# A change to a kernel

A Trainium2 kernel in Tile. Each change is traced through the code before it is run; then its result is given, and at the end why.

## The inputs

From the reference program:

~~~python
D_MODEL = 1024
BATCH = 1
SEQ = 1024
DEPTH = 2
N_MIXERS = 4
GROUP_WIDTH = D_MODEL // N_MIXERS
HEAD_DIM = 64
N_GROUP_HEADS = GROUP_WIDTH // HEAD_DIM
D_FF = 4 * D_MODEL
N_MOD = 6
RMS_EPS = 1e-6
NEG_INF = -1e30
ROPE_THETA = 500000.0
ROPE_DIM = HEAD_DIM // 4
CONV_WIDTH = 3
CMP_BLOCK = 32
CMP_STRIDE = 16
CMP_HIDDEN = 2 * HEAD_DIM
SLC_BLOCK = 64
N_SLC = 16
N_INIT_BLOCKS = 1
N_LOCAL_BLOCKS = 2
FORCE_BONUS = 1e4
WINDOW = 512
Q_BLOCK = 128
N_BRANCH = 3
GLA_DK = HEAD_DIM // 2
GLA_DV = HEAD_DIM
GLA_RANK = 16
GLA_TAU = 16.0
GLA_CHUNK = 64
GMLP_CHUNK = 128
GMLP_DIM = GROUP_WIDTH // N_GROUP_HEADS
SPLIT_SIZES = (
    GROUP_WIDTH, GROUP_WIDTH, GROUP_WIDTH,
    GROUP_WIDTH, 2 * N_BRANCH * HEAD_DIM, N_BRANCH * N_GROUP_HEADS,
    N_GROUP_HEADS * GLA_DK, N_GROUP_HEADS * GLA_DK,
    N_GROUP_HEADS * GLA_DV, N_GROUP_HEADS * GLA_DV, GLA_RANK,
    GROUP_WIDTH, GROUP_WIDTH,
)
D_IN_PROJ = sum(SPLIT_SIZES)
kernel_name = 'hybrid_parallel_group_block'
def setup_inputs(seed: int = 0) -> dict:
    key = jax.random.key(seed)
    ks = jax.random.split(key, 20)
    nrm = lambda k, shape, s: jax.random.normal(k, shape, jnp.float32) * s
    positions = (jax.random.randint(ks[2], (BATCH, 1), 0, SEQ, dtype=jnp.int32)
                 + jnp.arange(SEQ, dtype=jnp.int32)[None, :])
    return {
        'x': nrm(ks[0], (BATCH, SEQ, D_MODEL), 1.0),
        'c': nrm(ks[1], (BATCH, D_MODEL), 1.0),
        'positions': positions,
        'w_in': nrm(ks[3], (DEPTH, D_MODEL, D_IN_PROJ), D_MODEL ** -0.5),
        'conv_w': nrm(ks[4], (DEPTH, CONV_WIDTH, GROUP_WIDTH), CONV_WIDTH ** -0.5),
        'cmp_pos': nrm(ks[5], (DEPTH, 2, CMP_BLOCK, HEAD_DIM), 0.1),
        'cmp_w1': nrm(ks[6], (DEPTH, 2, CMP_BLOCK * HEAD_DIM, CMP_HIDDEN), (CMP_BLOCK * HEAD_DIM) ** -0.5),
        'cmp_w2': nrm(ks[7], (DEPTH, 2, CMP_HIDDEN, HEAD_DIM), CMP_HIDDEN ** -0.5),
        'gla_gate_w2': nrm(ks[8], (DEPTH, GLA_RANK, N_GROUP_HEADS * GLA_DK), GLA_RANK ** -0.5),
        'gla_gate_b': nrm(ks[9], (DEPTH, N_GROUP_HEADS * GLA_DK), 0.1),
        'gmlp_ws': nrm(ks[10], (DEPTH, N_GROUP_HEADS, GMLP_CHUNK, GMLP_CHUNK), 0.5 * GMLP_CHUNK ** -0.5),
        'gmlp_b': 1.0 + nrm(ks[11], (DEPTH, N_GROUP_HEADS, GMLP_CHUNK), 0.1),
        'grp_gain': 1.0 + nrm(ks[12], (DEPTH, D_MODEL), 0.1),
        'w_o': nrm(ks[13], (DEPTH, D_MODEL, D_MODEL), D_MODEL ** -0.5),
        'norm_g': 1.0 + nrm(ks[14], (DEPTH, 4, D_MODEL), 0.1),
        'w_mod': nrm(ks[15], (DEPTH, D_MODEL, N_MOD * D_MODEL), D_MODEL ** -0.5),
        'b_mod': nrm(ks[16], (DEPTH, N_MOD * D_MODEL), 0.02),
        'w_up': nrm(ks[17], (DEPTH, D_MODEL, D_FF), D_MODEL ** -0.5),
        'w_down': nrm(ks[18], (DEPTH, D_FF, D_MODEL), D_FF ** -0.5),
    }
def setup_inputs(seed=0):
    import zlib
    import numpy as np
    out = dict(_drawn_inputs(seed))
    spreads = {}
    factors = {'cmp_pos': 3.356}
    for name, (base, spread) in spreads.items():
        noise = np.random.default_rng([zlib.crc32(name.encode()), seed]).standard_normal(out[name].shape)
        drawn = base * np.exp(spread * noise) if base else spread * noise
        out[name] = __import__('jax').numpy.asarray(drawn.astype(out[name].dtype))
    for name, factor in factors.items():
        out[name] = (out[name] * factor).astype(out[name].dtype)
    return out
~~~

## The kernel

This version passes the check below. Parts that the changes do not touch are left out, as marked.

~~~python
from contextlib import ExitStack
import concourse.bass as bass
import concourse.tile as tile
from concourse import mybir
from concourse._compat import with_exitstack
F32 = mybir.dt.float32
F32R = mybir.dt.float32r
I32 = mybir.dt.int32
AF = mybir.ActivationFunctionType
ALU = mybir.AluOpType
AX = mybir.AxisListType.X
PSUM = bass.MemoryType.PSUM
DRAM = bass.MemoryType.DRAM
DEPTH = 2
T = 512
LATER = {(0, 0): 0, (0, 1): 800, (1, 0): 800, (1, 1): 800}
TT = ("mm", "mm", "t")
NEG = -1e30
EPS = 1e-6
G = 4
NGRP = 32 // G
SHUF = list(range(8, 16)) + list(range(8)) + list(range(16, 32))
TWO_PI = 6.283185307179586
MAGIC = 12582912.0
SIN_C = [1.0 / 6227020800, -1.0 / 39916800, 1.0 / 362880, -1.0 / 5040, 1.0 / 120, -1.0 / 6]
COS_C = [1.0 / 479001600, -1.0 / 3628800, 1.0 / 40320, -1.0 / 720, 1.0 / 24, -1.0 / 2]
# ... lines 27 to 30 left out
def trunk_kernel(ctx, tc, xT, c, pos, freq, sel, w_in, conv_w, cmp_pos, cmp_w1, cmp_w2,
# ... lines 32 to 34 left out
    V, A, P, PE = nc.vector, nc.scalar, nc.gpsimd, nc.tensor
    dma = nc.sync.dma_start
    def pool(name, bufs=1, **k):
        return ctx.enter_context(tc.tile_pool(name=name, bufs=bufs, **k))
    def region(name, side="left"):
        return tc.tile_pool(name=name, bufs=1, reuse_waits="tile", side=side)
    const = pool("const")
    hp = pool("h")
    work = pool("work")
    dram = pool("dram", space=DRAM)
    psum = pool("psum", space=PSUM)
    def ps(tag, shape=(128, 512)):
        return psum.tile(list(shape), F32, name="ps_" + tag, tag=tag,
                         bufs={"mm": 2, "ff": 2, "s": 2, "t": 1, "pv": 1}[tag])
    def nt():
        return work.tile([128, T], F32, name="nt", tag="nt", bufs=3)
    def otile():
        return work.tile([128, T], F32, name="of", tag="of", bufs=6)
    def htile():
        return hp.tile([128, T], F32R, name="h", tag="h", bufs=32)
    A.preload_act_table_set("natural_log_exp_and_others")
    ident = const.tile([128, 128], F32, name="ident")
    ones = const.tile([128, 128], F32, name="ones")
    bones = const.tile([128, 128], F32, name="bones")
    tri = const.tile([128, 128], F32, name="tri")
    cm = const.tile([128, 512], F32, name="cm")
    fm = const.tile([128, 128], F32, name="fm")
    cmpm = const.tile([128, 88], F32, name="cmpm")
    eps = const.tile([128, 1], F32, name="eps")
# ... lines 64 to 79 left out
    par = []
    for l in range(DEPTH):
        d = {}
        for name, shape in (("ng", [128, 4, 8]), ("bmod", [128, 48]), ("conv", [128, 3, 2]),
                            ("pos", [128, 32]), ("gain", [128, 8]), ("mod", [128, 6, 8]),
                            ("A1", [128, 8]), ("G1", [128, 8]), ("A2", [128, 8]), ("G2", [128, 8])):
            d[name] = const.tile(shape, F32, name=f"{name}{l}")
        par.append(d)
    def load_params(l, names):
        src = {"ng": norm_g, "bmod": b_mod, "conv": conv_w, "pos": cmp_pos, "gain": gains}
        for n in names:
            dma(out=par[l][n], in_=src[n][l])
    KS = const.tile([128, 1024], F32R, name="KS")
    KW = const.tile([128, 1024], F32R, name="KW")
    VS = const.tile([128, 8, 128], F32R, name="VS")
    VW = const.tile([128, 8, 128], F32R, name="VW")
    KC = const.tile([128, 2, 64], F32, name="KC")
    VC = const.tile([64, 128], F32R, name="VC")
    conv_halo = const.tile([128, 2, 2], F32, name="conv_halo")
    cmp_halo = const.tile([128, 16], F32, name="cmp_halo")
    st_carry = const.tile([128, 64], F32, name="st_carry")
    V.memset(KC, 0.0)
    def sub(out, a, b):
        V.tensor_tensor(out=out, in0=a, in1=b, op=ALU.subtract)
    def mul(out, a, b, eng=V):
        eng.tensor_tensor(out=out, in0=a, in1=b, op=ALU.mult)
    def add(out, a, b, eng=V):
        eng.tensor_tensor(out=out, in0=a, in1=b, op=ALU.add)
    def stt(out, a, s, b, op0, op1):
        V.scalar_tensor_tensor(out=out, in0=a, scalar=s, in1=b, op0=op0, op1=op1)
    def load(tile, src):
        dma(out=tile, in_=src)
        return tile
    def logsig(out, x, tmp):
        A.activation(tmp, x, AF.Abs)
        A.activation(tmp, tmp, AF.Exp, scale=-1.0)
        A.activation(tmp, tmp, AF.Ln, bias=1.0)
        stt(out, x, 0.0, tmp, ALU.min, ALU.subtract)
    RAWB = {"a": 3, "f": 4, "b": 3}
    HLB = {"a": 4, "f": 6, "b": 4}
    lane_pool = {"a": work}
    def wraw(lane, src, shape):
        raw = lane_pool[lane].tile(shape, F32, name="raw_" + lane, tag="raw_" + lane, bufs=RAWB[lane])
        dma(out=raw, in_=src)
        return raw
    def wtile(lane, shape):
        return lane_pool[lane].tile(shape, F32R, name="w_" + lane, tag="w_" + lane, bufs=HLB[lane])
    def wunit(lane, src, shape):
        raw = wraw(lane, src, shape)
        hi = wtile(lane, shape)
        A.copy(hi, raw)
        lo = wtile(lane, shape)
        sub(lo, raw, hi.bitcast(F32))
        return hi, lo
    def mm3(ps_ap, wh, wl, xh, xl, start, stop):
        PE.matmul(ps_ap, wh, xh, start=start, stop=False)
        PE.matmul(ps_ap, wh, xl, start=False, stop=False)
        PE.matmul(ps_ap, wl, xh, start=False, stop=stop)
    def gemm(ps_ap, lane, src, h, order=(0, 1, 2, 3, 4, 5, 6, 7)):
        for kh in (order[0] // 4, order[4] // 4):
            hi, lo = wunit(lane, src[:, 4 * kh:4 * kh + 4, :], [128, 4, 128])
            for kk in order:
                if kk // 4 == kh:
                    k = kk % 4
                    mm3(ps_ap, hi[:, k, :], lo[:, k, :], h[kk][0], h[kk][1],
                        kk == order[0], kk == order[7])
    def rms_R(tiles, inv_n, pt="t", cs=slice(0, T), mk=nt):
        acc = mk()[:, cs]
        A.activation(acc, tiles[0][:, cs], AF.Square)
        for t in tiles[1:]:
            sq = mk()[:, cs]
            A.activation(sq, t[:, cs], AF.Square)
            add(acc, acc, sq)
        p = ps(pt)[:, cs]
        with tc.high_priority(offset=400):
            PE.matmul(p, ones, acc, start=True, stop=True)
            return rstd(p, inv_n, mk()[:, cs])
    def rstd(p, inv_n, R):
        A.activation(R, p, AF.Ln, bias=eps, scale=inv_n)
        A.activation(R, R, AF.Exp, scale=-0.5)
        return R
    def make_h(xt, R, Ac, shc):
        h = []
        for k in range(8):
            t = nt()
            stt(t, xt[k], Ac[:, k:k + 1], R, ALU.mult, ALU.mult)
            hi, lo = htile(), htile()
            A.activation(hi, t, AF.Identity, bias=shc[:, k:k + 1])
            stt(lo, t, shc[:, k:k + 1], hi.bitcast(F32), ALU.add, ALU.subtract)
            h.append((hi, lo))
        return h
    def group_out(y, pt, gain):
        R = rms_R(y, 1.0 / 256, pt)
        for k in range(2):
            stt(y[k], y[k], gain[:, k:k + 1], R, ALU.mult, ALU.mult)
        return y
    def split(t):
        hi, lo = htile(), htile()
        A.copy(hi, t)
        sub(lo, t, hi.bitcast(F32))
        return hi, lo
    def residual(y, Gc, R, xo, xnew, cs=slice(0, T)):
        for k in range(8):
            yk = y[k][:, cs]
            stt(yk, yk, Gc[:, k:k + 1], R, ALU.mult, ALU.mult)
            add(yk, yk, xo(k)[:, cs])
            dma(out=xnew[:, k, cs], in_=yk)
    def mod_col(l, j, k, mk):
        mp = work.tile([128, 2], F32, name="mp", tag="mp", bufs=4)
        for kh in range(2):
            raw = mk(w_mod[l, 8 * j + k, :, kh * T:kh * T + T], [128, T])
            V.tensor_tensor_reduce(out=raw, in0=raw, in1=cond[kh], scale=1.0, scalar=0.0,
                                   op0=ALU.mult, op1=ALU.add, accum_out=mp[:, kh:kh + 1])
        stt(par[l]["mod"][:, j, k:k + 1], mp[:, 0:1], mp[:, 1:2], par[l]["bmod"][:, 8 * j + k:8 * j + k + 1],
            ALU.add, ALU.add)
    def mod_scale(l, j, ks):
        d = par[l]
        m = d["mod"][:, j, ks]
        if j in (1, 4):
            stt(d["A1" if j == 1 else "A2"][:, ks], m, 1.0, d["ng"][:, 0 if j == 1 else 2, ks],
                ALU.add, ALU.mult)
        if j in (2, 5):
            mul(d["G1" if j == 2 else "G2"][:, ks], m, d["ng"][:, 1 if j == 2 else 3, ks])
    cond = [const.tile([128, T], F32, name=f"cond{hf}") for hf in range(2)]
    def mods_start():
        with region("su") as su:
            def mk(src, shape):
                t = su.tile(shape, F32, name="mw", tag="mw", bufs=12)
                dma(out=t, in_=src)
                return t
            for hf in range(2):
                t1, t2 = (su.tile([128, T], F32, name="ct", tag="ct", bufs=4) for _ in range(2))
                dma(out=cond[hf], in_=c[:, hf * T:hf * T + T].to_broadcast([128, T]))
                logsig(t2, cond[hf], t1)
                A.activation(t2, t2, AF.Exp)
                mul(cond[hf], cond[hf], t2)
            xt = load_x(0)
            load_params(0, ("ng", "bmod"))
            R = rms_R(xt, 1.0 / 1024)
            for k in range(8):
                for j in (0, 1):
                    mod_col(0, j, k, mk)
                mod_scale(0, 1, slice(k, k + 1))
        load_params(0, ("conv", "pos", "gain"))
        load_params(1, ("ng", "bmod", "conv", "pos", "gain"))
        return xt, R
    def mods(l, js):
        def mk(src, shape):
            t = work.tile(shape, F32, name="mr", tag="mr", bufs=2)
            dma(out=t, in_=src)
            return t
        for j in js:
            for k in range(8):
                mod_col(l, j, k, mk)
            mod_scale(l, j, slice(0, 8))
    cosd = dram.tile([2, 128, T], F32, name="cosd")
    sind = dram.tile([2, 128, T], F32, name="sind")
    def rope_tables():
        with region("rp") as rp:
            def tk(n):
                return rp.tile([128, 8, 8], F32, name=n)
            fr = rp.tile([128, 1, 8], F32, name="fr")
            dma(out=fr, in_=freq.unsqueeze(0).to_broadcast([128, 1, 8]))
            sl = rp.tile([17, 256], F32, name="sl")
            dma(out=sl, in_=sel)
            pi = rp.tile([128, 8, 1], I32, name="pi")
            dma(out=pi, in_=pos.unsqueeze(2))
            pf = rp.tile([128, 8, 1], F32, name="pf")
            V.tensor_copy(pf, pi)
            a, n, x2, sn, cs = tk("a"), tk("n"), tk("x2"), tk("sn"), tk("cs")
            mul(a, pf.to_broadcast([128, 8, 8]), fr.to_broadcast([128, 8, 8]))
            V.tensor_scalar(out=n, in0=a, scalar1=1.0 / TWO_PI, scalar2=MAGIC,
                            op0=ALU.mult, op1=ALU.add)
            V.tensor_scalar(out=n, in0=n, scalar1=MAGIC, scalar2=None, op0=ALU.subtract)
            for cc in (C1, C2, C3):
                stt(a, n, -cc, a, ALU.mult, ALU.add)
            V.tensor_scalar(out=a, in0=a, scalar1=0.5, scalar2=None, op0=ALU.mult)
            mul(x2, a, a)
            for p, co in ((sn, SIN_C), (cs, COS_C)):
                V.tensor_scalar(out=p, in0=x2, scalar1=co[0], scalar2=None, op0=ALU.mult)
                for cc in co[1:]:
                    stt(p, p, cc, x2, ALU.add, ALU.mult)
            stt(sn, sn, 1.0, a, ALU.add, ALU.mult)
            V.tensor_scalar(out=cs, in0=cs, scalar1=1.0, scalar2=None, op0=ALU.add)
            sc = rp.tile([128, 8, 17], F32, name="sc")
            stt(sc[:, :, 0:8], sn, 2.0, cs, ALU.mult, ALU.mult)
            stt(n, sn, -2.0, sn, ALU.mult, ALU.mult)
            V.tensor_scalar(out=sc[:, :, 8:16], in0=n, scalar1=1.0, scalar2=None, op0=ALU.add)
            V.memset(sc[:, :, 16:17], 1.0)
            for hf in range(2):
                tp = ps("t", (17, 4, 128))
                for j in range(4):
                    PE.transpose(tp[:, j, :], sc[:, 4 * hf + j, :], ident)
                st = rp.tile([17, T], F32, name="st", bufs=2)
                A.copy(st.rearrange("p (j t) -> p j t", j=4), tp)
                for w, dst in ((0, cosd), (128, sind)):
                    p = ps("s")
                    PE.matmul(p, sl[:, w:w + 128], st, start=True, stop=True)
                    o = rp.tile([128, T], F32, name="o", bufs=4)
                    A.copy(o, p)
                    dma(out=dst[hf], in_=o)
    CONV0, GMLP0, GLA0, NSA0 = 0, 6, 10, 17
    def conv_part(l, hf, h, rg, lane, st_):
        d = par[l]
        y = []
        for k in range(2):
            p = ps("mm")
            gemm(p, lane, w_in[l, CONV0 + 3 * k], h)
            ah = rg.tile([128, T], F32, name="ah", tag="ah", bufs=2)
            A.copy(ah, p)
            p = ps("mm")
            gemm(p, lane, w_in[l, CONV0 + 3 * k + 1], h)
            z = rg.tile([128, T + 2], F32, name="z", tag="z", bufs=2)
            if hf == 0:
                V.memset(z[:, 0:2], 0.0)
            else:
                V.tensor_copy(z[:, 0:2], conv_halo[:, k, :])
            mul(z[:, 2:T + 2], p, ah)
            if hf == 0:
                V.tensor_copy(conv_halo[:, k, :], z[:, T:T + 2])
            yk = otile()
            V.tensor_scalar(out=yk, in0=z[:, 0:T], scalar1=d["conv"][:, 0, k:k + 1], scalar2=None,
                            op0=ALU.mult)
            stt(yk, z[:, 1:T + 1], d["conv"][:, 1, k:k + 1], yk, ALU.mult, ALU.add)
            stt(yk, z[:, 2:T + 2], d["conv"][:, 2, k:k + 1], yk, ALU.mult, ALU.add)
            p = ps("mm")
            gemm(p, lane, w_in[l, CONV0 + 3 * k + 2], h)
            mul(yk, yk, p)
            y.append(yk)
        return group_out(y, st_[1], d["gain"][:, 0:2])
    def gmlp_part(l, hf, h, rg, lane, st_):
        d = par[l]
        wsT = rg.tile([128, 4, 128], F32, name="wsT")
        dma(out=wsT, in_=gmlp_ws[l])
        P.affine_select(out=wsT, in_=wsT, pattern=[[0, 4], [1, 128]], compare_op=ALU.is_ge,
                        fill=0.0, base=0, channel_multiplier=-1)
        bg = rg.tile([128, 2, 128], F32, name="bg")
        for g in range(4):
            r0 = 64 * (g % 2)
            dma(out=bg[r0:r0 + 64, g // 2, :], in_=gmlp_b[l, g:g + 1].to_broadcast([64, 128]))
        us = []
        xms = []
        for k in range(2):
            p = ps("mm")
            gemm(p, lane, w_in[l, GMLP0 + k], h)
            vf = rg.tile([128, T], F32, name="vf", tag="gv", bufs=3)
            A.copy(vf, p)
            vt = ps(st_[1], (128, 8, 64))
            for j in range(4):
                PE.transpose(vt[:, 2 * j:2 * j + 2, :], vf[:, 128 * j:128 * j + 128], ident)
            mean = rg.tile([128, 8, 1], F32, name="mean", bufs=2)
            V.reduce_sum(out=mean, in_=vt, axis=AX)
            V.tensor_scalar(out=mean, in0=mean, scalar1=1.0 / 64, scalar2=None, op0=ALU.mult)
            xm = rg.tile([128, 8, 64], F32, name="xm", tag="gx", bufs=2)
            sub(xm, vt, mean.to_broadcast([128, 8, 64]))
            sq = rg.tile([128, 8, 64], F32, name="sq", tag="gv", bufs=3)
            A.activation(sq, xm, AF.Square)
            var = rg.tile([128, 8, 1], F32, name="var", bufs=2)
            V.reduce_sum(out=var, in_=sq, axis=AX)
            A.activation(var, var, AF.Ln, bias=eps, scale=1.0 / 64)
            A.activation(var, var, AF.Exp, scale=-0.5)
            mul(xm, xm, var.to_broadcast([128, 8, 64]))
            xms.append(xm)
        y = []
        for k in range(2):
            mx = ps(st_[0], (128, 4, 128))
            for j in range(4):
                for g in range(2):
                    PE.matmul(mx[64 * g:64 * g + 64, j, :], xms[k][:, 2 * j + g, :],
                              wsT[:, 2 * k + g, :], start=True, stop=True)
            t2 = otile()
            add(t2.rearrange("p (j t) -> p j t", j=4), mx, bg[:, k:k + 1, :].to_broadcast([128, 4, 128]))
            p = ps("mm")
            gemm(p, lane, w_in[l, GMLP0 + 2 + k], h)
            mul(t2, t2, p)
            y.append(t2)
        return group_out(y, st_[1], d["gain"][:, 6:8])
    def gate_part(l, hf, h, gr, rg, lane):
        p = ps("mm")
        gemm(p, lane, w_in[l, GLA0], h)
        lrT = rg.tile([32, T], F32, name="lrT")
        V.memset(lrT, 1.0)
        A.copy(lrT[0:16], p[0:16])
        gates = gr.tile([128, 4, 12], F32, name="gates")
        gtmp = gr.tile([128, 4, 12], F32, name="gtmp")
        gs = nt()
        A.copy(gs[0:64], p[0:64])
        gp = ps("t", (128, 4, 64))
        for j in range(4):
            PE.transpose(gp[:, j, :], gs[0:64, 128 * j:128 * j + 128], ident[0:64, 0:64])
        logsig(gates, gp[:, :, 32:44], gtmp)
        A.activation(gates, gates, AF.Exp)
        return gates, lrT
    def gla_part(l, hf, h, rg, lane, st_, lrT):
        d = par[l]
        def gt(shape=(128, T)):
            return rg.tile(list(shape), F32, name="g", tag="g", bufs=10)
        def inproj(k):
            p = ps("mm")
            gemm(p, lane, w_in[l, GLA0 + k], h)
            return p
        w2g = rg.tile([17, 128], F32, name="w2g")
        dma(out=w2g[0:16], in_=gla_w2[l])
        dma(out=w2g[16:17], in_=gla_b[l:l + 1])
        z = ps(st_[0], (128, 4, 128))
        for j in range(4):
            PE.matmul(z[:, j, :], lrT[0:17, 128 * j:128 * j + 128], w2g, start=True, stop=True)
        la, tmp = gt((128, 4, 128)), gt((128, 4, 128))
        logsig(la, z, tmp)
        bp = ps(st_[0], (128, 4, 128))
        for j in range(4):
            PE.matmul(bp[:, j, :], la[:, j, :], tri, start=True, stop=True)
        b = gt((128, 8, 64))
        A.copy(b, bp.rearrange("p j t -> p (j t)").rearrange("p (n t) -> p n t", n=8))
        dec = rg.tile([128, 8, 1], F32, name="dec")
        A.activation(dec, b[:, :, 63:64], AF.Exp, scale=1.0 / 16)
        d1 = gt((128, 8, 64))
        sub(d1, b, b[:, :, 32:33].to_broadcast([128, 8, 64]))
        p = inproj(1)
        lq = gt()
        A.activation(lq, p, AF.Copy, scale=32.0 ** -0.5)
# ... lines 401 to 410 left out
        A.activation(k3, k3, AF.Exp, scale=1.0 / 16)
# ... lines 412 to 414 left out
        A.activation(q2, q2, AF.Exp, scale=1.0 / 16)
# ... lines 416 to 440 left out
        st = rg.tile([128, 9, 64], F32, name="st")
# ... lines 442 to 463 left out
        for j in range(4):
# ... lines 465 to 471 left out
            for r in range(2):
                rs = slice(64 * r, 64 * r + 64)
                A.copy(am[rs, :, rs], att[rs, :, rs])
            P.affine_select(out=am, in_=am, pattern=[[0, 4], [1, 128]], compare_op=ALU.is_ge,
                            fill=0.0, base=0, channel_multiplier=-1)
# ... lines 477 to 486 left out
            for k in range(2):
                A.copy(osb[k][:, 128 * j:128 * j + 128], o[:, k, :])
        y = []
        for k in range(2):
            sq = otile()
            A.activation(sq, osb[k], AF.Square)
            p = ps(st_[1])
            PE.matmul(p, bones, sq, start=True, stop=True)
            A.activation(sq, p, AF.Ln, bias=eps, scale=1.0 / 64)
            A.activation(sq, sq, AF.Exp, scale=-0.5)
            mul(sq, sq, osb[k])
            mul(sq, sq, sgs[k])
            y.append(sq)
        return group_out(y, st_[1], d["gain"][:, 4:6])
    def nsa_part(l, hf, h, rg, gates):
        d = par[l]
        ns = 32 * (hf + 1)
        def pt(shape=(128, T)):
            return rg.tile(list(shape), F32, name="p", tag="P", bufs=3)
        def bt(shape=(128, T)):
            return hp.tile(list(shape), F32, name="bp", tag="h", bufs=32)
        def small(shape=(128, 4, 2)):
            return rg.tile(list(shape), F32, name="sm", tag="sm", bufs=16)
        def inproj(k):
            p = ps("mm")
            gemm(p, "a", w_in[l, NSA0 + k], h)
            return p
        w2c = wraw("a", cmp_w2[l], [128, 2, 64])
        p = inproj(0)
        kvt = rg.tile([128, 528], F32, name="kvt")
        if hf == 0:
            V.memset(kvt[:, 0:16], 0.0)
        else:
            V.tensor_copy(kvt[:, 0:16], cmp_halo)
        A.copy(kvt[:, 16:528], p)
        if hf == 0:
            V.tensor_copy(cmp_halo, kvt[:, 512:528])
        cos, sin = (rg.tile([128, T], F32, name="cs", tag="q", bufs=4) for _ in range(2))
        dma(out=cos, in_=cosd[hf])
        dma(out=sin, in_=sind[hf])
        def rope(dst, src):
            sw, u = pt(), pt()
            V.stream_shuffle(out=sw, in_=src, mask=SHUF)
            mul(sw, sw, sin, eng=P)
            mul(u, src, cos, eng=P)
            add(dst, sw, u)
        p = inproj(1)
        ks = pt()
        A.copy(ks, p)
        rope(ks, ks)
        tk = slice(hf * T, hf * T + T)
        V.tensor_copy(KS[0:64, tk], ks[0:64])
        sub(KS[64:128, tk], ks[0:64], KS[0:64, tk].bitcast(F32))
        V.tensor_copy(KW[64:128, tk], ks[64:128])
        sub(KW[0:64, tk], ks[64:128], KW[64:128, tk].bitcast(F32))
        p = inproj(2)
        vf = pt()
        A.copy(vf, p)
        vt = ps("t", (128, 4, 128))
        for j in range(4):
            PE.transpose(vt[:, j, :], vf[:, 128 * j:128 * j + 128], ident)
        js = slice(4 * hf, 4 * hf + 4)
        for dst, c0 in ((VS, 0), (VW, 64)):
            A.copy(dst[:, js, 0:64], vt[:, :, c0:c0 + 64])
            sub(dst[:, js, 64:128], vt[:, :, c0:c0 + 64], dst[:, js, 0:64].bitcast(F32))
        qs = rg.tile([128, 2, T], F32, name="qs")
        qr = rg.tile([128, 2, T], F32, name="qr")
# ... lines 554 to 557 left out
        def compress():
            k4 = kvt.rearrange("p (a m r) -> p a m r", m=8, r=2)
            p4 = d["pos"].rearrange("p (b m r) -> p b m r", b=2, r=2)
            hid = ps("mm", (32, 2, 128))
            for jj in range(2):
                z = rg.tile([128, 16, 32], F32, name="zc", tag="P", bufs=3)
# ... lines 564 to 579 left out
            hp_ = ps("mm", (128, 2, 32))
# ... lines 581 to 584 left out
            kc = ps("mm", (128, 2, 64))
# ... lines 586 to 591 left out
            vc = ps("mm", (128, 64))
# ... lines 593 to 599 left out
        for j in range(4):
            i = 4 * hf + j
            tj = slice(128 * j, 128 * j + 128)
            qh = rg.tile([128, 4, 128], F32R, name="qh", tag="q", bufs=4)
            ql = rg.tile([128, 4, 128], F32R, name="ql", tag="q", bufs=4)
# ... lines 605 to 615 left out
            TG = ("t",) if (l, hf) == (0, 0) else TT
            def attend(cols, kn, vst, last, h0=0, nh=4):
                tt[0] += 1
                tp = ps(TG[tt[0] % len(TG)], (128, nh, 128))
                for hh in range(nh):
                    PE.transpose(tp[0:kn, hh, :], cols(h0 + hh), ident)
                th = wtile("a", [128, nh, 128])
                A.copy(th[0:kn], tp[0:kn])
                tl = wtile("a", [128, nh, 128])
                sub(tl[0:kn], tp[0:kn], th[0:kn].bitcast(F32))
                PE.matmul(pv[:, h0:h0 + nh, :], vst, th[0:kn], start=first[0], stop=False)
                PE.matmul(pv[:, h0:h0 + nh, :], vst, tl[0:kn], start=False, stop=last)
                first[0] = False
            def weights(L, gate, nm=None):
                nh = L.shape[1]
                s = small((128, nh, 2))
# ... lines 632 to 650 left out
            def gate(bi):
                return gates[:, j, :].rearrange("p (h b) -> p h b", b=3)[:, :, bi:bi + 1]
            def branch(bi, KX, VX, pieces, far, h0, nh, last):
                two = far or len(pieces) == 2
                NM, L = small((128, nh, 2)), small((128, nh, 2))
# ... lines 656 to 701 left out
                for pi, (k0, kn) in enumerate(pieces):
                    for kk in range(kn):
                        attend(lambda hh: tiles[pi, hh - h0][:, 128 * kk:128 * kk + 128], 128,
                               VX[:, k0 + kk, :], last and k0 + kk == i, h0, nh)
            if i < 4:
                branch(1, KS, VS, [(0, i + 1)], False, 0, 4, False)
            else:
                branch(1, KS, VS, [(0, 4), (4, i - 3)], False, 0, 4, False)
            branch(2, KW, VW, [(max(0, i - 3), min(i + 1, 4))], i >= 4, 0, 4, False)
            sp = ps("s", (128, 4, 64))
            for k in range(2):
                PE.matmul(sp[:, 2 * k:2 * k + 2, 0:ns], qs[:, k, tj], KC[:, :, 0:ns],
                          start=True, stop=True)
            pc = pt((128, 4, 64))
            add(pc[:, :, 0:ns], sp[:, :, 0:ns], cmpm[:, 56 - 8 * i:56 - 8 * i + ns].unsqueeze(1).to_broadcast([128, 4, ns]))
            V.memset(pc[:, :, 0:1], NEG)
            nm = small((128, 4, 1))
            V.reduce_max(out=nm, in_=pc[:, :, 0:ns], axis=AX, negate=True)
            V.tensor_scalar(out=nm, in0=nm, scalar1=-0.1 * NEG, scalar2=None, op0=ALU.min)
            L = small()
            for hh in range(4):
                A.activation(pc[:, hh, 0:ns], pc[:, hh, 0:ns], AF.Exp, bias=nm[:, hh, :],
                             accum_out=L[:, hh, 0:1])
            V.tensor_scalar(out=L[:, :, 0:1], in0=L[:, :, 0:1], scalar1=1e-30, scalar2=None, op0=ALU.max)
            s = weights(L, gate(0))
            mul(pc[:, :, 0:ns], pc[:, :, 0:ns], s[:, :, 0:1].to_broadcast([128, 4, ns]))
            attend(lambda hh: pc[:, hh, 0:ns], ns, VC[0:ns, :], True)
            for r in range(2):
                yr = yN[64 * r:64 * r + 64, :, tj]
                pr = pv.rearrange("p (k r) t -> p k r t", r=2)[:, :, r, :]
                A.copy(yr, pr[0:64])
                add(yr, pr[64:128], yr)
        return [yN[:, 0, :], yN[:, 1, :]]
    xa = [dram.tile([2, 128, 8, T], F32, name=f"xa{l}") for l in range(DEPTH)]
    xb = dram.tile([2, 128, 8, T], F32, name="xb")
    h2 = {}
    def ytile():
        return work.tile([128, T], F32, name="y", tag="y", bufs=8)
    def norm(l, hf, xt, R=None):
        d = par[l]
        if R is None:
            R = rms_R(xt, 1.0 / 1024)
        return make_h(xt, R, d["A1"], d["mod"][:, 0, :])
    def mix(l, hf, h, between=None):
        d = par[l]
        gain = d["gain"]
        with ExitStack() as es:
            gr = es.enter_context(region("gates"))
            if l == 0 and hf == 0:
                sx = ("ff", "ff", "ff")
                with region("wb", "right") as lane_pool["b"]:
                    with region("gl", "right") as rg:
                        gates, lrT = gate_part(l, hf, h, gr, rg, "a")
                        rope_tables()
                        yn = nsa_part(l, hf, h, es.enter_context(region("ns")), gates)
                        ol = gla_part(l, hf, h, rg, "b", sx, lrT)
                    with region("cv", "right") as rg, region("gm", "right") as rg2:
                        og = gmlp_part(l, hf, h, rg2, "b", sx)
                        oc = conv_part(l, hf, h, rg, "b", sx)
                    mods(0, (2, 3, 4))
                lane_pool["f"] = pool("ff", side="right")
            else:
                sx = ("s", "t", "pv")
                with region("cv") as rg, region("gm") as rg2:
                    oc = conv_part(l, hf, h, rg, "a", sx)
                    og = gmlp_part(l, hf, h, rg2, "a", sx)
                with region("gl") as rg:
                    gates, lrT = gate_part(l, hf, h, gr, rg, "a")
                    ol = gla_part(l, hf, h, rg, "a", sx, lrT)
                yn = nsa_part(l, hf, h, es.enter_context(region("ns")), gates)
            on = group_out(yn, "t", gain[:, 2:4])
            outs = [split(t) for t in oc + og + ol + on]
        res = None
        with region("wo") as rg:
            y = []
            for o in range(8):
                p = ps("mm")
                gemm(p, "a", w_o[l, o], outs, range(8))
                yo = rg.tile([128, T], F32, name="yo", tag="yo", bufs=8)
                A.copy(yo, p)
                y.append(yo)
            if between is not None:
                res = between()
            with tc.high_priority(offset=-LATER[l, hf]):
                R = rms_R(y, 1.0 / 1024)
                residual(y, d["G1"], R,
                         lambda k: load(rg.tile([128, T], F32, name="xo", tag="xo", bufs=4),
                                        (xT[hf] if l == 0 else xb[hf])[:, k, :]), xa[l][hf])
                R = rms_R(y, 1.0 / 1024)
                h2[hf] = make_h(y, R, d["A2"], d["mod"][:, 3, :])
        return res
    def ff(l, hf):
        d = par[l]
        h = h2[hf]
        y = [None] * 8
        hid = {}
        ffp = lane_pool["f"]
        def up(n):
            p = ps("ff")
            gemm(p, "f", w_up[l, n], h)
            r = ffp.tile([128, T], F32, name="r", tag="r", bufs=1)
            A.activation(r, p, AF.Relu)
            A.activation(r, r, AF.Square)
            hi = ffp.tile([128, T], F32R, name="hid", tag="hid", bufs=8)
            A.copy(hi, r)
            lo = ffp.tile([128, T], F32R, name="hid", tag="hid", bufs=8)
            sub(lo, r, hi.bitcast(F32))
            hid[n] = (hi, lo)
        def wlast(n):
            raw = wraw("f", w_down[l, NGRP - 1, n], [128, G, 128])
            hi, lo = (hp.tile([128, G, 128], F32R, name="wl", tag="h", bufs=32) for _ in range(2))
            A.copy(hi, raw)
            sub(lo, raw, hi.bitcast(F32))
            return hi, lo
        def down(g, cs=slice(0, T), ws=None):
            for n in range(8):
                hi, lo = ws[n] if ws else wunit("f", w_down[l, g, n], [128, G, 128])
                p = ps("ff")[:, cs]
                for k in range(G):
                    xh, xl = hid[G * g + k]
                    mm3(p, hi[:, k, :], lo[:, k, :], xh[:, cs], xl[:, cs], k == 0, k == G - 1)
                if g == 0:
                    y[n] = ytile()
                    A.copy(y[n], p)
                else:
                    add(y[n][:, cs], y[n][:, cs], p)
        last = (l, hf) == (DEPTH - 1, 1)
        parts = [slice(0, T // 2), slice(T // 2, T)] if last else [slice(0, T)]
        def spare():
            return hp.tile([128, T], F32, name="sp", tag="h", bufs=32)
        xo = [load(spare(), xa[l][hf][:, k, :]) for k in range(8)] if last else None
        def finish(cs, R):
            residual(y, d["G2"], R,
                     (lambda k: xo[k]) if last else
                     (lambda k: load(ffp.tile([128, T], F32, name="xo", tag="hid", bufs=8), xa[l][hf][:, k, :])),
                     xb[hf] if l + 1 < DEPTH else out[hf], cs)
        for n in range(G):
            up(n)
        for g in range(NGRP):
            if g + 1 < NGRP:
                up(G * g + G)
                down(g)
                for n in range(G * g + G + 1, min(G * g + 2 * G, 32)):
                    up(n)
        ws = [wlast(n) for n in range(8)] if last else None
        for cs in parts:
            down(NGRP - 1, cs, ws)
        Rs = [rms_R(y, 1.0 / 1024, cs=cs, mk=spare if last else nt) for cs in parts]
        for cs, R in zip(parts, Rs):
            finish(cs, R)
        return y
    def load_x(hf):
        xt = []
        for k in range(8):
            t = ytile()
            dma(out=t, in_=xT[hf, :, k, :])
            xt.append(t)
        return xt
    xt, R0 = mods_start()
    h = norm(0, 0, xt, R0)
    xt = load_x(1)
    h = mix(0, 0, h, lambda: norm(0, 1, xt))
    mix(0, 1, h)
    mods(0, (5,))
    mods(1, range(6))
    xt = ff(0, 0)
    h = norm(1, 0, xt)
    mix(1, 0, h)
    xt = ff(0, 1)
    h = norm(1, 1, xt)
    mix(1, 1, h)
    ff(1, 0)
    ff(1, 1)
def _columns():
    o = dict(a_h=0, a_b=256, a_c=512, q=768, k_cmp=1024, v_cmp=1088, k_slc=1152, v_slc=1216,
             k_win=1280, v_win=1344, n_g=1408, l_q=1420, l_k=1548, l_v=1676, l_g=1932,
             l_lr=2188, m_u=2204, m_v=2460)
    ch = []
# ... lines 880 to 898 left out
def _lay(inputs):
    import numpy as np
    g = {k: np.asarray(v) for k, v in inputs.items()}
    D = DEPTH
# ... lines 903 to 935 left out
def kernel(**inputs):
# ... lines 937 to 943 left out
    for name, a in _lay(inputs).items():
        a = _np.ascontiguousarray(a)
        arrays[f"in_{name}_dram"] = a
        args.append(nc.dram_tensor(f"in_{name}_dram", a.shape, _mybir.dt.from_np(a.dtype), kind="ExternalInput").ap())
    args.append(nc.dram_tensor("out_0_dram", (2, 128, 8, 512), F32, kind="ExternalOutput").ap())
# ... lines 949 to 954 left out
~~~

## The check

Each version is built for the chip and then run in the instruction-level simulator with its race detector on. The run must end, and the outputs must be finite and agree with the reference within bounds. A version can fail by a data race, a semaphore race, a deadlock, NaN or inf, wrong values, a read of memory that it has not written, or a refusal by the build. The simulator fills memory that was never written with NaN and refuses most reads of bytes that still belong to an earlier tile. Tile gives a tile its slot at its first write; tiles of one tag take their slots in the order in which the code first writes them, while other ready work may be reordered; a deadlock over slots is found when the kernel is built. The race detector takes semaphore waits and drains, with what follows from them, as order. Queue order serves between TensorE's matmuls and transposes, except in the row-tile case below; on another engine it does not order a compute instruction's write after an earlier compute instruction's read, whatever the distance. It also counts as data races, when nothing orders them, two engines on one PSUM bank and 32-partition quadrant, reads included; two matmuls from different row tiles of one tiling mode into one bank and quadrant; and two Pool instructions in which different Q7 cores both read or both write the same 16 partitions, the cores being counted from each operand's start partition. A wait on an engine's compute instruction covers its earlier compute instructions. Most reads of SBUF or PSUM bytes last written under another tensor's name are refused, padding included.

## Change 1, to the kernel above

~~~diff
--- before.py
+++ after.py
@@ -158,9 +158,9 @@
         A.activation(R, p, AF.Ln, bias=eps, scale=inv_n)
         A.activation(R, R, AF.Exp, scale=-0.5)
         return R
-    def make_h(xt, R, Ac, shc):
+    def make_h(xt, R, Ac, shc, ks=range(8)):
         h = []
-        for k in range(8):
+        for k in ks:
             t = nt()
             stt(t, xt[k], Ac[:, k:k + 1], R, ALU.mult, ALU.mult)
             hi, lo = htile(), htile()
@@ -184,14 +184,11 @@
             stt(yk, yk, Gc[:, k:k + 1], R, ALU.mult, ALU.mult)
             add(yk, yk, xo(k)[:, cs])
             dma(out=xnew[:, k, cs], in_=yk)
-    def mod_col(l, j, k, mk):
-        mp = work.tile([128, 2], F32, name="mp", tag="mp", bufs=4)
-        for kh in range(2):
-            raw = mk(w_mod[l, 8 * j + k, :, kh * T:kh * T + T], [128, T])
-            V.tensor_tensor_reduce(out=raw, in0=raw, in1=cond[kh], scale=1.0, scalar=0.0,
-                                   op0=ALU.mult, op1=ALU.add, accum_out=mp[:, kh:kh + 1])
-        stt(par[l]["mod"][:, j, k:k + 1], mp[:, 0:1], mp[:, 1:2], par[l]["bmod"][:, 8 * j + k:8 * j + k + 1],
-            ALU.add, ALU.add)
+    cond = const.tile([128, 1024], F32, name="cond")
+    def mod_dot(l, j, k, mk, acc):
+        raw = mk(w_mod[l, 8 * j + k], [128, 1024])
+        V.tensor_tensor_reduce(out=raw, in0=raw, in1=cond, scale=1.0, scalar=0.0,
+                               op0=ALU.mult, op1=ALU.add, accum_out=acc)
     def mod_scale(l, j, ks):
         d = par[l]
         m = d["mod"][:, j, ks]
@@ -200,38 +197,71 @@
                 ALU.add, ALU.mult)
         if j in (2, 5):
             mul(d["G1" if j == 2 else "G2"][:, ks], m, d["ng"][:, 1 if j == 2 else 3, ks])
-    cond = [const.tile([128, T], F32, name=f"cond{hf}") for hf in range(2)]
-    def mods_start():
-        with region("su") as su:
+    EARLY = (10, 17, 18, 19, 20, 21)
+    def start():
+        d = par[0]
+        early = {}
+        with region("kw", "right") as kw, region("su") as su:
             def mk(src, shape):
-                t = su.tile(shape, F32, name="mw", tag="mw", bufs=12)
+                t = su.tile(shape, F32, name="mw", tag="mw", bufs=5)
                 dma(out=t, in_=src)
                 return t
+            def wload(n, kh):
+                raw = kw.tile([128, 4, 128], F32, name="raw_k", tag="raw_k", bufs=6)
+                dma(out=raw, in_=w_in[0, n, :, 4 * kh:4 * kh + 4, :])
+                return raw
+            def wsplit(raw):
+                hi, lo = (kw.tile([128, 4, 128], F32R, name="w_k", tag="w_k", bufs=12) for _ in range(2))
+                A.copy(hi, raw)
+                sub(lo, raw, hi.bitcast(F32))
+                return hi, lo
             for hf in range(2):
+                cs = slice(hf * T, hf * T + T)
                 t1, t2 = (su.tile([128, T], F32, name="ct", tag="ct", bufs=4) for _ in range(2))
-                dma(out=cond[hf], in_=c[:, hf * T:hf * T + T].to_broadcast([128, T]))
-                logsig(t2, cond[hf], t1)
+                dma(out=cond[:, cs], in_=c[:, cs].to_broadcast([128, T]))
+                logsig(t2, cond[:, cs], t1)
                 A.activation(t2, t2, AF.Exp)
-                mul(cond[hf], cond[hf], t2)
+                mul(cond[:, cs], cond[:, cs], t2)
             xt = load_x(0)
             load_params(0, ("ng", "bmod"))
             R = rms_R(xt, 1.0 / 1024)
+            bm = d["bmod"].rearrange("p (j k) -> p j k", k=8)
+            ws = {}
             for k in range(8):
+                ma = work.tile([128, 2, 1], F32, name="ma", tag="ma", bufs=4)
                 for j in (0, 1):
-                    mod_col(0, j, k, mk)
+                    mod_dot(0, j, k, mk, ma[:, j, :])
+                add(d["mod"][:, 0:2, k:k + 1], ma, bm[:, 0:2, k:k + 1])
                 mod_scale(0, 1, slice(k, k + 1))
+                if k % 4 == 0:
+                    raws = [wload(n, k // 4) for n in EARLY]
+                h = make_h(xt, R, d["A1"], d["mod"][:, 0, :], (k,))
+                hs = h if k == 0 else hs + h
+                if k % 4 == 0:
+                    ws = {n: wsplit(r) for n, r in zip(EARLY, raws)}
+                for i, n in enumerate(EARLY):
+                    if k == 0:
+                        early[n] = ps(("mm", "mm", "ff", "ff", "s", "s")[i])
+                    hi, lo = ws[n]
+                    mm3(early[n], hi[:, k % 4, :], lo[:, k % 4, :], hs[k][0], hs[k][1], k == 0, k == 7)
         load_params(0, ("conv", "pos", "gain"))
         load_params(1, ("ng", "bmod", "conv", "pos", "gain"))
-        return xt, R
-    def mods(l, js):
+        return hs, early
+    def mods(l, j, pl, bufs):
         def mk(src, shape):
-            t = work.tile(shape, F32, name="mr", tag="mr", bufs=2)
+            t = pl.tile(shape, F32, name="mr", tag="mr", bufs=bufs)
             dma(out=t, in_=src)
             return t
-        for j in js:
-            for k in range(8):
-                mod_col(l, j, k, mk)
-            mod_scale(l, j, slice(0, 8))
+        ma = work.tile([128, 8], F32, name="mv", tag="mv", bufs=2)
+        for k in range(8):
+            mod_dot(l, j, k, mk, ma[:, k:k + 1])
+            if k == 7:
+                add(par[l]["mod"][:, j, :], ma, par[l]["bmod"][:, 8 * j:8 * j + 8])
+                mod_scale(l, j, slice(0, 8))
+            yield
+    def mods_all(todo, pl, bufs):
+        for l, j in todo:
+            yield from mods(l, j, pl, bufs)
     cosd = dram.tile([2, 128, T], F32, name="cosd")
     sind = dram.tile([2, 128, T], F32, name="sind")
     def rope_tables():
@@ -273,7 +303,7 @@
                 st = rp.tile([17, T], F32, name="st", bufs=2)
                 A.copy(st.rearrange("p (j t) -> p j t", j=4), tp)
                 for w, dst in ((0, cosd), (128, sind)):
-                    p = ps("s")
+                    p = ps("t")
                     PE.matmul(p, sl[:, w:w + 128], st, start=True, stop=True)
                     o = rp.tile([128, T], F32, name="o", bufs=4)
                     A.copy(o, p)
@@ -354,9 +384,11 @@
             mul(t2, t2, p)
             y.append(t2)
         return group_out(y, st_[1], d["gain"][:, 6:8])
-    def gate_part(l, hf, h, gr, rg, lane):
-        p = ps("mm")
-        gemm(p, lane, w_in[l, GLA0], h)
+    def gate_part(l, hf, h, gr, rg, lane, early={}):
+        p = early.get(GLA0)
+        if p is None:
+            p = ps("mm")
+            gemm(p, lane, w_in[l, GLA0], h)
         lrT = rg.tile([32, T], F32, name="lrT")
         V.memset(lrT, 1.0)
         A.copy(lrT[0:16], p[0:16])
@@ -498,7 +530,7 @@
             mul(sq, sq, sgs[k])
             y.append(sq)
         return group_out(y, st_[1], d["gain"][:, 4:6])
-    def nsa_part(l, hf, h, rg, gates):
+    def nsa_part(l, hf, h, rg, gates, early={}):
         d = par[l]
         ns = 32 * (hf + 1)
         def pt(shape=(128, T)):
@@ -508,8 +540,10 @@
         def small(shape=(128, 4, 2)):
             return rg.tile(list(shape), F32, name="sm", tag="sm", bufs=16)
         def inproj(k):
-            p = ps("mm")
-            gemm(p, "a", w_in[l, NSA0 + k], h)
+            p = early.get(NSA0 + k)
+            if p is None:
+                p = ps("mm")
+                gemm(p, "a", w_in[l, NSA0 + k], h)
             return p
         w2c = wraw("a", cmp_w2[l], [128, 2, 64])
         p = inproj(0)
@@ -737,12 +771,11 @@
     h2 = {}
     def ytile():
         return work.tile([128, T], F32, name="y", tag="y", bufs=8)
-    def norm(l, hf, xt, R=None):
+    def norm(l, hf, xt):
         d = par[l]
-        if R is None:
-            R = rms_R(xt, 1.0 / 1024)
+        R = rms_R(xt, 1.0 / 1024)
         return make_h(xt, R, d["A1"], d["mod"][:, 0, :])
-    def mix(l, hf, h, between=None):
+    def mix(l, hf, h, between=None, early={}):
         d = par[l]
         gain = d["gain"]
         with ExitStack() as es:
@@ -751,14 +784,16 @@
                 sx = ("ff", "ff", "ff")
                 with region("wb", "right") as lane_pool["b"]:
                     with region("gl", "right") as rg:
-                        gates, lrT = gate_part(l, hf, h, gr, rg, "a")
+                        gates, lrT = gate_part(l, hf, h, gr, rg, "a", early)
                         rope_tables()
-                        yn = nsa_part(l, hf, h, es.enter_context(region("ns")), gates)
+                        yn = nsa_part(l, hf, h, es.enter_context(region("ns")), gates, early)
                         ol = gla_part(l, hf, h, rg, "b", sx, lrT)
                     with region("cv", "right") as rg, region("gm", "right") as rg2:
                         og = gmlp_part(l, hf, h, rg2, "b", sx)
                         oc = conv_part(l, hf, h, rg, "b", sx)
-                    mods(0, (2, 3, 4))
+                    with region("md", "right") as rg:
+                        for _ in mods_all(((0, 2), (0, 3), (0, 4)), rg, 3):
+                            pass
                 lane_pool["f"] = pool("ff", side="right")
             else:
                 sx = ("s", "t", "pv")
@@ -790,7 +825,10 @@
                 R = rms_R(y, 1.0 / 1024)
                 h2[hf] = make_h(y, R, d["A2"], d["mod"][:, 3, :])
         return res
-    def ff(l, hf):
+    def ff(l, hf, todo=()):
+        with region("md") as rg:
+            return ff_body(l, hf, mods_all(todo, rg, 2))
+    def ff_body(l, hf, filler):
         d = par[l]
         h = h2[hf]
         y = [None] * 8
@@ -817,6 +855,7 @@
             for n in range(8):
                 hi, lo = ws[n] if ws else wunit("f", w_down[l, g, n], [128, G, 128])
                 p = ps("ff")[:, cs]
+                next(filler, None)
                 for k in range(G):
                     xh, xl = hid[G * g + k]
                     mm3(p, hi[:, k, :], lo[:, k, :], xh[:, cs], xl[:, cs], k == 0, k == G - 1)
@@ -857,17 +896,14 @@
             dma(out=t, in_=xT[hf, :, k, :])
             xt.append(t)
         return xt
-    xt, R0 = mods_start()
-    h = norm(0, 0, xt, R0)
+    h, early = start()
     xt = load_x(1)
-    h = mix(0, 0, h, lambda: norm(0, 1, xt))
+    h = mix(0, 0, h, lambda: norm(0, 1, xt), early)
     mix(0, 1, h)
-    mods(0, (5,))
-    mods(1, range(6))
-    xt = ff(0, 0)
+    xt = ff(0, 0, ((0, 5), (1, 0), (1, 1)))
     h = norm(1, 0, xt)
     mix(1, 0, h)
-    xt = ff(0, 1)
+    xt = ff(0, 1, ((1, 2), (1, 3), (1, 4), (1, 5)))
     h = norm(1, 1, xt)
     mix(1, 1, h)
     ff(1, 0)
~~~

### Trace

1. The diff, in order.
 - `make_h`: gains `ks`; same `nt` and `h` tags.
 - `mod_col` becomes `mod_dot`: one 1024-wide `tensor_tensor_reduce` against one `cond` [128, 1024].
 - `mods_start` becomes `start`: `mw` 5 × 4096 B, right region `kw` (`raw_k` 6, `w_k` 12), six early PSUM tiles in tags mm, ff, s.
 - `mods` becomes a generator with tags `mr` and `mv`; `mods_all` chains them.
 - `rope_tables`: `ps("s")` becomes `ps("t")`.
 - `gate_part`, `nsa_part`, `mix`: take `early`. `norm` loses `R`.
 - `mix(0, 0)`: mods (0, 2..4) run in region `md`, 3 bufs.
 - `ff`: opens `md`, 2 bufs; `down` calls `next(filler, None)`.
 - Driver: (0,5), (1,0), (1,1) move into `ff(0, 0)`; (1,2) to (1,5) move into `ff(0, 1)`.

2. `mod_dot` operands. The old source was `w_mod[l, 8 * j + k, :, kh * T:kh * T + T]` for kh 0 and 1, so `w_mod[l, 8 * j + k]` is [128, 1024] and fills the `mr` or `mw` tile. `ma[:, j, :]` is [128, 1], as is `ma[:, k:k + 1]` in `mods`. `add(d["mod"][:, 0:2, k:k + 1], ma, bm[:, 0:2, k:k + 1])` has three [128, 2, 1] operands, and `bm` index (j, k) is flat column 8j + k, the old one. All of it is SBUF on VectorE starting at partition 0. The indices agree.

3. Early matmuls. For k = 0, `early` gets 10 and 17 in mm, 18 and 19 in ff, 20 and 21 in s: six tiles, six banks, each tag at its limit of 2. The RMS sum uses t, the seventh. Does interleaving six groups clear partial sums? `mm3(..., k == 0, k == 7)` starts each group once, at its first matmul. The Trainium skill's PSUM page limits the clearing to the bank and quadrants of that output, and each group has its own bank. At k = 3, `ws[n]` still holds kh = 0 and index 3. At k = 4, `raws` is reloaded for kh = 1, `ws` is rebuilt, and index k % 4 = 0 is used. At k = 7 every group stops. The sums hold all eight k in the order 0 to 7.

4. Slots of `kw`. Six units need 12 `w_k` tiles, which is the whole tag. At k = 4 the second set of 12 waits for the k = 3 matmuls, issued earlier in code; those need only `hs[0..3]`. `raw_k` has 6 slots, each freed by copy and subtraction. No wait points forward. `hs` holds 16 `h` tiles out of 32, as before.

5. Early tiles and later PSUM allocations. Could a tag be wanted before its early tile is released? `gate_part` reads early[10], then uses t. `rope_tables` now uses t for both `tp` and `p`: `tp` is copied to `st` before `p` is written, `p` is copied to `o`, then the next `p`. One slot is enough in that order. With the old `ps("s")` it would have waited on 20 and 21, which are only read in `nsa_part`; the t tag avoids that. `nsa_part` reads 17, 18, 19 through `inproj(0..2)`, then uses `vt` in t. The projections of q are in lines left out, but `NSA0 + 3` and `NSA0 + 4` are 20 and 21. `compress` uses mm and the attention uses s only afterwards. `gla_part` wants ff after 18 and 19 were read. This closes for the printed lines.

6. Space in `start`. Printed const tiles: 4 × 512 + 2048 + 512 + 352 + 4 = 4964; parameters 2 × 824 = 1648; KS, KW, VS, VW 16384; KC and VC 1024; halos and carry 336; cond 4096. Total 28452. `h` 65536. `work`: nt 6144, of 12288, raw_a 6144, w_a 8192, y 16384, about 200 of small tiles, 49352. Sum 143340. `kw` is 36864, `su` 20480 + 8192 = 28672. Total 208876 against about 208 KiB, about 4 KiB spare before padding. The passing kernel, with `mr` 4096 more in `work`, held in `mix(1, 0)` the ff pool of 38912 and at least 25152 of `ns` tiles: 143340 + 4096 + 38912 + 25152 = 211500, already more than the new figure. The new peak is below one that built.

7. `md` regions. In `mix(0, 0)`, 12288 B on the right after gl, cv and gm closed: smaller than gl's 20480 of `g` alone. In `ff`, 8192 on the left beside 38912 on the right: about 190 KB in all.

8. Filler count. `down` runs 8 groups of 8, so 64 calls of `next`. `ff(0, 0)` needs 3 × 8 = 24. Call 8 runs k = 7 of (0,5), writing `mod` and G2 of layer 0; call 24 finishes (1,1), writing A1 of layer 1. Both fall by the end of g = 2, before `finish` reads `d["G2"]` and before `norm(1, 0)`. `ff(0, 1)` needs 32 calls, done at the end of g = 3.

9. Who writes each modulation column before its first read? Layer 0: j = 0, 1 in `start`; 2, 3, 4 in `mix(0, 0)` before the `wo` region; 5 in `ff(0, 0)`. All come before their reads. Layer 1: 0 and 1 in `ff(0, 0)`, before `norm(1, 0)`. The next driver lines are:
 `h = norm(1, 0, xt)`, `mix(1, 0, h)`, `xt = ff(0, 1, ((1, 2), (1, 3), (1, 4), (1, 5)))`.
 What does `mix(1, 0)` read? At its end, with l = 1, `residual(y, d["G1"], R, ...)` reads par[1]["G1"], and `make_h(y, R, d["A2"], d["mod"][:, 3, :])` reads par[1]["A2"] and mod column 3. G1 is written only by `mod_scale(1, 2, ...)`, A2 only by `mod_scale(1, 4, ...)`, and column 3 only by `mods(1, 3)`. All three now run inside `ff(0, 1)`, later in the code. The removed line `mods(1, range(6))` stood before `ff(0, 0)` and was what covered these reads.

10. Could the scheduler rescue it? `tc.high_priority(offset=-LATER[1, 0])` delays the reads by priority only. Dependencies follow the code order: the read of G1 comes first and the later write is a write after read, so it must wait for the reader. G1 and A2 have no other writer at all; their const tiles have never been written when `stt(yk, yk, Gc[:, k:k + 1], R, ...)` takes its scalar. No left-out line plausibly fills them: the passing code has `mod_scale` for it, and `load_params` loads only ng, bmod, conv, pos, gain.

11. Weighing. Steps 2 to 8 close. Step 9 is certain on every schedule: the layer 1 gate of `mix(1, 0)` reads [128, 8] of G1 before anything wrote it, then A2 and mod column 3. Those bytes are unwritten, which would show as a refused read or as NaN from that point. Since tiles take their slot at first write, the build might object earlier, in its own form, to a tile read first. The forecast is a failure by a read of memory never written.

Verdict before the run: it reads memory that it has not written, or goes out of bounds (chance of passing: 3 in 100).

### Result

The version read memory that it had not written, or went out of bounds.

~~~text
RuntimeError: Attempt to read data for sbuf tensor G11_112 (id: 31) accessed memory that's uninitialized
~~~

## Trying a fix

Step 9 found this fault. `G11_112` carries the name built by `f"{name}{l}"` from `G1` and l = 1, the tile that `mix(1, 0)` reads before `mods(1, 2)` writes it. The repair also covers `A2` and modulation column 3 by moving (1, 2) to (1, 4) into `ff(0, 0)`.

~~~diff
--- before.py
+++ after.py
@@ -901,8 +901,8 @@
     h = mix(0, 0, h, lambda: norm(0, 1, xt), early)
     mix(0, 1, h)
-    xt = ff(0, 0, ((0, 5), (1, 0), (1, 1)))
+    xt = ff(0, 0, ((0, 5), (1, 0), (1, 1), (1, 2), (1, 3), (1, 4)))
     h = norm(1, 0, xt)
     mix(1, 0, h)
-    xt = ff(0, 1, ((1, 2), (1, 3), (1, 4), (1, 5)))
+    xt = ff(0, 1, ((1, 5),))
     h = norm(1, 1, xt)
     mix(1, 1, h)
~~~

`ff(0, 0)` now needs 6 × 8 = 48 of its 64 filler calls, so every layer 1 column that `mix(1, 0)` reads is written by the end of g = 5. Column 5 takes 8 calls in `ff(0, 1)`, before `ff(1, 0)` reads `G2`. Tile sizes and buffer counts stay the same. The build and the earlier simulation already passed; the remaining risk is a fault hidden in the unrun layer 1 part or in the final values. Chance of passing: 90 in 100.

The patched version passed the check.

The pass confirms that 48 filler calls fit in `ff(0, 0)` and that no later fault showed; it does not test the three moved pairs one by one, and the patched version was not run on a chip. The try said that the earlier simulation had already passed. It had not: it ended at the refused read of `G11_112`, so it had only run as far as that read. The patch cures the order. It gives up the placement of (1, 2), (1, 3) and (1, 4) in `ff(0, 1)`, which keeps only (1, 5). Consuming those pairs between `ff(0, 0)` and `mix(1, 0, h)` would be another place (not run).

## Why change 1 failed

Every modulation column needs its writer earlier in the code than its first reader, since Tile takes dependencies from code order. The rule comes from the code and the simulator's refusal. Before the change, `mods(1, range(6))` ahead of `ff(0, 0)` protected every layer 1 reader. A chip would be harmed too: by the code, the layer 1 residual would be scaled by whatever bytes lay in the unwritten slot (not run).

The trace in hindsight. The forecast was right. Step 9 decided it, by matching each column's writer with its first reader across the driver calls; step 10 closed off a rescue by the scheduler. Both hold. The recounts hold: 28452 for const, 143340 with `h` and `work`, 208876 for `start`, and 24 and 32 filler calls against 64. The result settles the doubt in step 11: the build did not object and the simulator refused the read. The pass of the patched version settles the space, slot and early-PSUM doubts of steps 3 to 8 for the check. Step 5 rested partly on left-out lines for the q projections and for `compress`, and step 6 on const tiles that may be left out.

To carry over. When a precomputation is moved out of one early block into work spread over later calls, list each value's first reader in driver order, the other uses of the same layer's parameters included, and check that the call which finishes its writer comes earlier in the code.
